# A change to a kernel

A Trainium2 kernel in Tile for eight cores. Each change is traced through the code before it is run; then its result is given, and at the end why.

## The inputs

From the reference program:

~~~python
D_MODEL = 1024
BATCH = 1
SEQ = 256
DEPTH = 2
HEAD_DIM = 64
FOX_HEADS = 8
SB_HEADS = 8
DIFF_HEADS = 4
DIFF_VDIM = 2 * HEAD_DIM
FOX_WIDTH = FOX_HEADS * HEAD_DIM
SB_WIDTH = SB_HEADS * HEAD_DIM
DIFF_QK_WIDTH = DIFF_HEADS * 2 * HEAD_DIM
DIFF_V_WIDTH = DIFF_HEADS * DIFF_VDIM
BRANCH_WIDTH = 512
N_BRANCHES = 3
Q_BLOCK = 128
FFN_DIM = 3584
N_EXPERTS = 8
TOP_K = 2
RMS_EPS = 1e-6
ALIBI_MAX_BIAS = 8.0
N_DENSE = (DEPTH + 1) // 2
N_MOE = DEPTH // 2
SPLIT_SIZES = (FOX_WIDTH, FOX_WIDTH, FOX_WIDTH, FOX_HEADS,
               SB_WIDTH, SB_WIDTH, SB_WIDTH,
               DIFF_QK_WIDTH, DIFF_QK_WIDTH, DIFF_V_WIDTH,
               N_BRANCHES * D_MODEL)
IN_DIM = sum(SPLIT_SIZES)
kernel_name = 'hybrid_fox_stickbreak_diffattn_moe_block'
_drawn_inputs = setup_float32
def setup_float32(seed: int = 0) -> dict:
    key = jax.random.key(0)
    ks = jax.random.split(key, 20)
    f32 = jnp.float32
    def nrm(k, shape, s):
        return jax.random.normal(k, shape, f32) * s
    return {
        'x': nrm(ks[0], (BATCH, SEQ, D_MODEL), 1.0),
        'c': nrm(ks[1], (BATCH, D_MODEL), 1.0),
        'w_ada': nrm(ks[2], (DEPTH, 2, D_MODEL, 3 * D_MODEL), D_MODEL ** -0.5),
        'b_ada': nrm(ks[3], (DEPTH, 2, 3 * D_MODEL), 0.01),
        'norm_g': 1.0 + nrm(ks[4], (DEPTH, 4, D_MODEL), 0.02),
        'w_in': nrm(ks[5], (DEPTH, D_MODEL, IN_DIM), D_MODEL ** -0.5),
        'fox_f_bias': 2.0 + nrm(ks[6], (DEPTH, FOX_HEADS), 0.5),
        'diff_lambda': nrm(ks[7], (DEPTH, 4, HEAD_DIM), 0.1),
        'diff_subln_g': 1.0 + nrm(ks[8], (DEPTH, DIFF_VDIM), 0.02),
        'w_branch': nrm(ks[9], (DEPTH, N_BRANCHES, BRANCH_WIDTH, D_MODEL), BRANCH_WIDTH ** -0.5),
        'w_out': nrm(ks[10], (DEPTH, D_MODEL, D_MODEL), D_MODEL ** -0.5),
        'ffn_w_gate': nrm(ks[11], (N_DENSE, D_MODEL, FFN_DIM), D_MODEL ** -0.5),
        'ffn_w_up': nrm(ks[12], (N_DENSE, D_MODEL, FFN_DIM), D_MODEL ** -0.5),
        'ffn_w_down': nrm(ks[13], (N_DENSE, FFN_DIM, D_MODEL), FFN_DIM ** -0.5),
        'moe_router': nrm(ks[14], (N_MOE, D_MODEL, N_EXPERTS), D_MODEL ** -0.5),
        'moe_w_gate': nrm(ks[15], (N_MOE, N_EXPERTS, D_MODEL, FFN_DIM), D_MODEL ** -0.5),
        'moe_w_up': nrm(ks[16], (N_MOE, N_EXPERTS, D_MODEL, FFN_DIM), D_MODEL ** -0.5),
        'moe_w_down': nrm(ks[17], (N_MOE, N_EXPERTS, FFN_DIM, D_MODEL), FFN_DIM ** -0.5),
    }
def setup_float32(seed=0):
    import zlib
    import numpy as np
    out = dict(_drawn_inputs(seed))
    spreads = {}
    factors = {}
    for name, (base, spread) in spreads.items():
        noise = np.random.default_rng([zlib.crc32(name.encode()), seed]).standard_normal(out[name].shape)
        drawn = base * np.exp(spread * noise) if base else spread * noise
        out[name] = __import__('jax').numpy.asarray(drawn.astype(out[name].dtype))
    for name, factor in factors.items():
        out[name] = (out[name] * factor).astype(out[name].dtype)
    return out
def setup_inputs():
    return {k: jnp.asarray(v).astype(jnp.bfloat16) for k, v in setup_float32(0).items()}
~~~

## The kernel

This version passes the check below. Parts that the changes do not touch are left out, as marked.

~~~python
import math
from concourse import mybir
import concourse.bass as bass
from concourse.masks import make_identity
from concourse.dve_ops import TENSOR_MUL_SAT
BF = mybir.dt.bfloat16
HF = mybir.dt.float16
F32 = mybir.dt.float32
AF = mybir.ActivationFunctionType
OP = mybir.AluOpType
AX = mybir.AxisListType
C8 = ("core_a", "core_b", "hbm")
G = [list(range(8))]
D = 1024
S = 256
NEG = -60000.0
FMAX = 3.4028234663852886e38
I32 = mybir.dt.int32
U32 = mybir.dt.uint32
ET = mybir.EngineType
def input_shard_spec():
    return {
# ... lines 23 to 33 left out
def kernel(tc, ins, outs):
# ... lines 35 to 39 left out
    LIMIT = 3.3
    def wload(o, i):
# ... lines 42 to 47 left out
        for q in range(len(last) - 1, -1, -1):
            if tot + last[q][1] > LIMIT:
                tc.add_manual_dep(ins_.ins, last[q][0].ins.name,
                                  mybir.DependencyInfo(mybir.DependencyClass.Sync, mybir.DependencyReason.DATA), reason="pace")
                break
            tot += last[q][1]
        last.append((ins_, cost))
        return ins_
    def after(a, b):
        tc.add_manual_dep(a.ins, b.ins.name,
                          mybir.DependencyInfo(mybir.DependencyClass.NoSync, mybir.DependencyReason.DATA), reason="order")
    PE, ACT, DVE = nc.tensor, nc.scalar, nc.vector
    WA, WB, WC = 8, 10, 4
    act = ACT.activation
    def table(f):
        ACT.preload_act_table(f)
    def exp_table():
        ACT.preload_act_table_set("natural_log_exp_and_others")
    with tc.sbuf_pool(name="const", bufs=1) as cp, tc.sbuf_pool(name="wgt", bufs=1) as wp, \
            tc.sbuf_pool(name="act", bufs=1) as ap, tc.sbuf_pool(name="sm", bufs=1) as sp, \
            tc.psum_pool(name="ps", bufs=1) as pp, \
            tc.manual_schedule(engines={ET.PE, ET.Activation, ET.DVE}):
        crow = cp.tile([8, 128], BF, name="crow")
        ACT.dma_start(out=crow[:], in_=ins["c"].rearrange("o (k p) -> (o k) p", p=128))
        prow = cp.tile([128, 128], BF, name="prow")
# ... lines 73 to 76 left out
        dlam = sp.tile([128, 2, 4, 64], BF, name="dlam", tag="spz")
        rout = cp.tile([128, 8, 8], BF, name="rout")
        exp_table()
        x_sb = ap.tile([128, 2, D], BF, name="x_sb", tag="yr")
        wload(x_sb[:, 0], ins["x"][0].rearrange("(t p) d -> p t d", p=128)[:, 0])
        def slot(nm):
            return wp.tile([128, 12032], BF, name=nm, tag="big", bufs=6)
        wada = {}
        slots = {n: slot(n) for n in ("adas", "mix0", "ffnf", "mix1", "ffnm0", "ffnm1")}
        adas = slots["adas"]
        wada00 = ap.tile([128, 3072], BF, name="wada00", tag="gm")
        def load_ada(l, h):
            i = 2 * l + h - 1
            t = (adas[:, 3072 * i:3072 * i + 3072] if i >= 0 else wada00[:]).rearrange("p (k f) -> p k f", k=8)
            src = ins["w_ada"][l, h].rearrange("(k p) f -> p k f", p=128)
            for q in range(4):
                wload(t[:, 2 * q:2 * q + 2], src[:, 2 * q:2 * q + 2])
            wada[l, h] = t
# ... lines 95 to 97 left out
        xo = ap.tile([32, D], BF, name="xo", tag="at")
        fb = cp.tile([128, 2], BF, name="fb")
        for l in range(2):
            nc.sync.dma_start(out=fb[:, l:l + 1], in_=ins["fox_f_bias"][l, bass.ds(pid_sp, 1)].unsqueeze(0).broadcast_to([128, 1]))
        identb = cp.tile([128, 128], BF, name="identb")
        make_identity(nc, identb[:])
        ident = cp.tile([128, 128], HF, name="ident")
        make_identity(nc, ident[:])
        def const(name, dt, v, n=128):
            t = cp.tile([128, n], dt, name=name)
            DVE.memset(t[:], v)
            return t
        def sel(t, step, op, fill, base, cm):
            nc.gpsimd.affine_select(out=t[:], in_=t[:], pattern=[[step, t.shape[-1]]], compare_op=op, fill=fill, base=base, channel_multiplier=cm)
# ... lines 112 to 121 left out
        big = ap.tile([128, 384], F32, name="big", tag="az")
        DVE.memset(big[:], 0.0)
        sgs = [ap.tile([128, 256], BF, name=f"sgs{i}") for i in range(2)]
        ats = [ap.tile([128, 256], BF, name=f"ats{i}") for i in range(4)]
# ... lines 126 to 129 left out
        sl = ap.tile([128, 4, 256], F32, name="sl", tag="oe")
        nc.gpsimd.iota(sl[:, 0, :], pattern=[[1, 256]], base=0, channel_multiplier=0, allow_small_or_imprecise_dtypes=True)
        sel(pctri, 1, OP.is_ge, 0.0, 0, -1)
        sel(cmask, -1, OP.is_ge, NEG, 0, 1)
# ... lines 134 to 136 left out
        iota = cp.tile([128, 512], HF, name="iota")
        nc.gpsimd.iota(iota[:], pattern=[[1, 512]], base=1, channel_multiplier=0, allow_small_or_imprecise_dtypes=True)
        iota8 = cp.tile([128, 8], F32, name="iota8")
        nc.gpsimd.iota(iota8[:], pattern=[[1, 8]], base=0, channel_multiplier=0, allow_small_or_imprecise_dtypes=True)
        def warm(n, w=512, bank=0):
            if n:
                t = pp.tile([128, 512], F32, name="warm", tag=f"bank{bank}")
                for _ in range(n):
                    PE.matmul(t[:, 0:w], ident[:], iotaz[:, 0:w], start=True, stop=True)
        W = {}
        def load_mixer(l):
            wi = ins["w_in"][l].rearrange("(k p) f -> p k f", p=128)
            hdp = pid_sp // 2
            sl_ = slots[f"mix{l}"]
            o = [0]
            def part(n, k):
                o[0] += n
                return sl_[:, o[0] - n:o[0]].rearrange("p (k f) -> p k f", k=k)
            t2 = part(3072, 8)
            t1 = part(3072, 8)
            t3 = part(3072, 8)
            tb = part(1024, 8)
            tb2 = part(512, 4)
            to = part(1024, 1)[:, 0, :]
            tf = part(8, 8)
            wload(tf, wi[:, :, bass.ds(pid_sp + 1536, 1)])
            def dpart(j, b):
                for q in range(2):
                    wload(t2[:, 4 * q:4 * q + 4, 128 * j:128 * j + 128], wi[:, 4 * q:4 * q + 4, bass.ds(hdp * 128 + b, 128)])
            def hpart(j, b):
                wload(t1[:, :, 64 * j:64 * j + 64], wi[:, :, bass.ds(pid_sp * 64 + b, 64)])
            dpart(0, 3080)
            dpart(1, 3592)
            for j, b in enumerate([0, 1544, 512, 2056]):
                hpart(j, b)
            dpart(2, 4104)
            hpart(4, 1024)
            hpart(5, 2568)
            for j in range(3):
                for q in range(2):
                    wload(t3[:, 4 * q:4 * q + 4, 128 * j:128 * j + 128], wi[:, 4 * q:4 * q + 4, bass.ds(pid_sp * 128 + 4616 + 1024 * j, 128)])
            wload(tb[0:64], ins["w_branch"][l, 0].rearrange("(r p) f -> p r f", p=64))
            wload(tb[64:128], ins["w_branch"][l, 1].rearrange("(r p) f -> p r f", p=64))
            wload(tb2, ins["w_branch"][l, 2].rearrange("(r p) f -> p r f", p=128))
            wload(to, ins["w_out"][l])
            W[l] = (t1, t2, tf, t3, tb, tb2, to)
        def gcol(j, f):
            return 128 * f + 512 * j
        def load_ffn(gsrc, usrc, dsrc, nm):
            sl_ = slots.pop(f"ffn{nm}", None) or slot(f"ffn{nm}")
            t = sl_[:, 0:7168].rearrange("p (k f) -> p k f", k=8)
            g = gsrc.rearrange("(k p) f -> p k f", p=128)
            u = usrc.rearrange("(k p) f -> p k f", p=128)
            for q in range(4):
                wload(t[:, 2 * q:2 * q + 2, 0:448], g[:, 2 * q:2 * q + 2, :])
                wload(t[:, 2 * q:2 * q + 2, 512:896], u[:, 2 * q:2 * q + 2, 0:384])
            wload(t[:, :, 448:512], u[:, :, 384:448])
            d = sl_[:, 7168:7168 + 4096].rearrange("p (k f) -> p k f", k=4)
            ds_ = dsrc[0:384].rearrange("(k p) f -> p k f", p=128)
            for q in range(3):
                wload(d[:, q:q + 1, :], ds_[:, q:q + 1, :])
            if nm == "f":
                wload(d[64:128, 3, :], dsrc[384:448, :])
            else:
                wload(d[:, 3, :], dsrc[320:448, :])
            return t, d
# ... lines 203 to 207 left out
        pc_ = pp.tile([128, 1024], BF, name="ppar", tag="bank5")
        PE.transpose(pc_[:, 0:8], crow[:], identb[0:8, 0:8])
        c_sb = cp.tile([128, 8], F32, name="c_sb")
        DVE.tensor_copy(c_sb[:], pc_[:, 0:8])
        cs = cp.tile([128, 8], F32, name="cs")
# ... lines 213 to 216 left out
        csil = cp.tile([128, 8, 2], BF, name="csil")
        DVE.tensor_copy(csil[:, :, 0], cs[:])
        DVE.tensor_tensor(csil[:, :, 1], cs[:], csil[:, :, 0], op=OP.subtract)
        ppar2 = pp.tile([128, 1024], BF, name="ppar2", tag="bank6")
        PE.transpose(ppar2[:, 0:128], prow[:], identb[:])
        par = cp.tile([128, 128], F32, name="par")
# ... lines 223 to 226 left out
        identf = cp.tile([8, 8], F32, name="identf")
        DVE.tensor_copy(identf[:], ident[0:8, 0:8])
        iotaz = cp.tile([128, 512], BF, name="iotaz")
        DVE.memset(iotaz[:], 0.0)
        def ada_mm(ps, i, l, h):
            w = wada[l, h]
            for t in range(3):
                for k in range(8):
                    PE.matmul(ps[:, 6 * i + 2 * t:6 * i + 2 * t + 2], w[:, k, 128 * t:128 * t + 128], csil[:, k, :], start=(k == 0), stop=(k == 7))
        def exchange(*parts):
            dsts = [p[0] for p in parts]
            with tc.collective(replica_groups=G, shared_outs=dsts, sems=len(parts)) as cc:
                sems = list(cc.sems)
                inc = [cc.remote_dma_broadcast_einops(d, s_, remote_sem=r, **{kind: pat}) for (d, s_, kind, pat), r in zip(parts, sems)]
                for d, r, n in zip(dsts, sems, inc):
                    cc.wait_inc(r, n, acquire=[d])
        def gather(dst, src, pattern):
            exchange((dst, src, "repeat", pattern))
        mods = {}
        ss = cp.tile([128, 2], F32, name="ss")
        rs0 = cp.tile([128, 2], F32, name="rs0")
        junk = ap.tile([128, D], F32, name="junk", tag="hev", bufs=2)
        xh = ap.tile([128, 2, D], HF, name="xh", tag="yb")
        def x_hat(t):
            act(junk[:], x_sb[:, t, :], AF.Square, accum_out=ss[:, t:t + 1])
            act(rs0[:, t:t + 1], ss[:, t:t + 1], AF.Ln, scale=1.0 / D, bias=eps[:])
            act(rs0[:, t:t + 1], rs0[:, t:t + 1], AF.Exp, scale=-0.5)
            DVE.tensor_scalar_mul(xh[:, t, :], x_sb[:, t, :], rs0[:, t:t + 1])
        x_hat(0)
        psa = pp.tile([128, 512], F32, name="ada00", tag="bank7")
        ada_mm(psa, 0, 0, 0)
        ar = cp.tile([128, 3], F32, name="adar00")
        DVE.tensor_reduce(ar[:], psa[:, 0:6].rearrange("p (t a) -> p t a", a=2), axis=AX.X, op=OP.add)
        m0 = cp.tile([128, 3], F32, name="m0")
        DVE.tensor_tensor(m0[:], ar[:], bada[:, 0, :], op=OP.add)
        M0 = cp.tile([128, 24], F32, name="M0")
# ... lines 263 to 265 left out
        XB = [0, 0, 0, 0, 1, 1, 1, 2]
        pxt = [pp.tile([128, 4, 256], HF, name=f"xt{b}", tag=f"bank{b}") for b in range(3)]
        for t in range(2):
            for k in range(8):
                PE.transpose(pxt[XB[k]][:, k % 4, 128 * t:128 * t + 128], xh[:, t, 128 * k:128 * k + 128], ident[:])
        half = DVE.snap(pid_dve % 2)
        hd = DVE.snap(pid_dve // 2)
        for h in (3, 2, 1, 0):
            DVE.tensor_scalar_mul(sl[:, h, :], sl[:, 0, :], float(2.0 ** (-8.0 * (h + 1) / 4)))
        def prep(l, h):
            m = mods[l, h]
            A = cp.tile([128, 8], F32, name=f"A{l}{h}")
            DVE.tensor_scalar_add(A[:], m[:, 8:16], 1.0)
            DVE.tensor_tensor(A[:], A[:], gall[:, l, 2 * h, :], op=OP.mult)
            GG = cp.tile([128, 8], F32, name=f"GG{l}{h}")
            DVE.tensor_tensor(GG[:], m[:, 16:24], gall[:, l, 2 * h + 1, :], op=OP.mult)
            return A, m[:, 0:8], GG
        mp = {(0, 0): prep(0, 0)}
        nlam = cp.tile([128, 2], F32, name="nlam")
        hT = ap.tile([128, 8, S], HF, name="hT0", tag="hev", bufs=2)
        A, B, _ = mp[0, 0]
        for k in range(8):
            src = pxt[XB[k]][:, k % 4, :]
            if XB[k] != 1:
                DVE.tensor_scalar(hT[:, k, :], src, A[:, k:k + 1], B[:, k:k + 1], op0=OP.mult, op1=OP.add)
            else:
                act(hT[:, k, :], src, AF.Identity, scale=A[:, k:k + 1], bias=B[:, k:k + 1])
        mb = cp.tile([128, 256], HF, name="mb")
        DVE.tensor_tensor(mb[:], big[:, bass.ds(128 - half * 128, 256)], sl[:].rearrange("p a b -> p (a b)")[:, bass.ds(hd * 256, 256)], op=OP.add)
        nfb = cp.tile([128, 2], F32, name="nfb")
        DVE.tensor_scalar_mul(nfb[:], fb[:], -1.0)
        xT = cp.tile([128, 8, 32], F32, name="xT")
        sxx = cp.tile([128, 32], F32, name="sxx")
        msm = cp.tile([128, 3, 3], F32, name="msm")
        M3 = cp.tile([128, 3, 24], F32, name="M3")
        rout32 = cp.tile([128, 8, 8], F32, name="rout32")
        rB = cp.tile([8, 1], F32, name="rB")
        def small_setup():
            pt = pp.tile([128, 1024], BF, name="xot", tag="bank6")
            for k in range(8):
                PE.transpose(pt[:, 32 * k:32 * k + 32], xo[:, 128 * k:128 * k + 128], identb[0:32, 0:32])
            DVE.tensor_copy(xT[:].rearrange("p k t -> p (k t)"), pt[:, 0:256])
            own_squares()
            DVE.tensor_copy(rout32[:], rout[:])
        def own_squares():
            sq = sp.tile([128, 8, 32], BF, name="sqx", tag="vd")
            act(sq[:], xT[:], AF.Square)
            st = pp.tile([128, 512], F32, name="stx", tag="bank7")
            for k in range(8):
                PE.matmul(st[:, 0:32], oneD[:], sq[:, k, :], start=(k == 0), stop=(k == 7))
            DVE.tensor_copy(sxx[:], st[:, 0:32])
        LM = [(0, 1), (1, 0), (1, 1)]
        def later_mods(*which):
            n = len(which)
            a = LM.index(which[0])
            ps = pp.tile([128, 512], F32, name="adas", tag=f"bank{5 if n == 1 else 7}")
            for i, (l, h) in enumerate(which):
                ada_mm(ps, i, l, h)
            r = cp.tile([128, 3 * n], F32, name=f"adarr{n}")
            DVE.tensor_reduce(r[:], ps[:, 0:6 * n].rearrange("p (t a) -> p t a", a=2), axis=AX.X, op=OP.add)
            DVE.tensor_tensor(msm[:, a:a + n, :].rearrange("p a t -> p (a t)"), r[:], bada[:, 1 + a:1 + a + n, :].rearrange("p a t -> p (a t)"), op=OP.add)
            MM = cp.tile([128, 8, 3 * n], F32, name=f"MM{n}")
            def prepare():
                DVE.tensor_copy(M3[:, a:a + n, :].rearrange("p a (r t) -> p a r t", t=3), MM[:].rearrange("p r (a t) -> p a r t", t=3))
                for i, w in enumerate(which):
                    mods[w] = M3[:, a + i, :]
                    mp[w] = prep(*w)
            return prepare, (MM[:], msm[:, a:a + n, :].rearrange("p a t -> p (a t)"), "repeat", "R p t -> S p R t")
        def bk(v):
            return v.unsqueeze(2).broadcast_to([128, 8, 32])
        def bt(v):
            return v.unsqueeze(1).broadcast_to([128, 8, 32])
        def rsqrt_ms(o, i):
            act(o, i, AF.Ln, bias=eps[:])
            act(o, o, AF.Exp, scale=-0.5)
        def chain(yps, l, h, nxt, MM=None, warms=(0, 0)):
            y3 = yps.rearrange("p (k t) -> p k t", t=32)
            sqy = sp.tile([128, 8, 32], BF, name="sqy", tag="kT")
            act(sqy[:], y3, AF.Square)
            yg = sp.tile([128, 8, 32], F32, name="yg")
            DVE.tensor_tensor(yg[:], y3, bk(mp[l, h][2][:]), op=OP.mult)
            st = pp.tile([128, 512], F32, name="st", tag="bank7")
            for k in range(8):
                PE.matmul(st[:, 0:32], oneD[:], sqy[:, k, :], start=(k == 0), stop=(k == 7))
            r = sp.tile([128, 32], F32, name="rstd")
            if nxt is not None:
                xy = sp.tile([128, 8, 32], BF, name="xy", tag="dk")
                DVE.tensor_tensor(xy[:], xT[:], yg[:], op=OP.mult)
                sgg = sp.tile([128, 8, 32], BF, name="sgg", tag="qT")
                act(sgg[:], yg[:], AF.Square)
                st2 = pp.tile([128, 512], F32, name="st2", tag="bank1")
# ... lines 357 to 360 left out
            if nxt is None:
                rsqrt_ms(r[:], st[:, 0:32])
                DVE.tensor_tensor(yg[:], yg[:], bt(r[:]), op=OP.mult)
                xb = sp.tile([128, 8, 32], BF, name="xb", tag="dk")
# ... lines 365 to 367 left out
            xa = sp.tile([128, 8, 32], F32, name="xa")
            ya_ = sp.tile([128, 8, 32], F32, name="yga")
            A, B, _ = mp[nxt]
            DVE.tensor_tensor(xa[:], xT[:], bk(A[:]), op=OP.mult)
            DVE.tensor_tensor(ya_[:], yg[:], bk(A[:]), op=OP.mult)
            q = sp.tile([128, 32], F32, name="qs")
# ... lines 374 to 377 left out
            r2 = sp.tile([128, 32], F32, name="rstd2")
# ... lines 379 to 382 left out
            if nxt == (1, 1):
                pl = pp.tile([128, 512], F32, name="pl", tag="bank6")
                for k in range(8):
                    PE.matmul(pl[0:8, 0:32], rout32[:, k, :], xa[:, k, :], start=(k == 0), stop=(k == 7))
            hx = sp.tile([128, 8, 32], F32, name="hx", tag="yga")
            hm = sp.tile([128, 8, 32], HF, name="hm", tag="vs")
# ... lines 389 to 392 left out
            if nxt == (1, 1):
                lgo = sp.tile([8, 32], F32, name="lgo")
                DVE.tensor_tensor(lgo[:], pl[0:8, 0:32], r2[0:8, :], op=OP.mult)
                DVE.tensor_scalar_add(lgo[:], lgo[:], rB[:])
            ev = ap.tile([128, 8, S], HF, name="hev", tag="hev", bufs=2)
            parts = [(ev[:, c].rearrange("p k (r t) -> p k r t", t=32), hm[:, c], "repeat", "R p k t -> S p k R t") for c in H2]
            if nxt == (1, 1):
                lga = sp.tile([8, 8, 32], F32, name="lga")
                parts.insert(0, (lga[:], lgo[:], "repeat", "R p t -> S p R t"))
            exchange(*parts)
            DVE.tensor_tensor(yg[:], yg[:], bt(r[:]), op=OP.mult)
            DVE.tensor_tensor(xT[:], xT[:], yg[:], op=OP.add)
            if MM is not None:
                MM()
                prb = pp.tile([128, 512], F32, name="prb", tag="bank6")
                for k in range(8):
                    PE.matmul(prb[0:8, 0:1], rout32[:, k, :], M3[:, 2, k:k + 1], start=(k == 0), stop=(k == 7))
                DVE.tensor_copy(rB[:], prb[0:8, 0:1])
            if nxt == (1, 1):
                return ev, lga
            warm(warms[1])
            own_squares()
            warm(warms[0])
            return ev, lga
        def reduce_y(yacc, between=None, warms=0, wbank=0):
            yb = ap.tile([128, 8, 8, 32], HF, name="yb")
            for i in range(4):
                eng = DVE.tensor_copy if i % 2 == 0 else ACT.copy
                eng(yb[:].rearrange("p s k t -> p k s t")[:, 2 * i:2 * i + 2], yacc[i][:].rearrange("p (k s t) -> p k s t", k=2, t=32))
            yr = ap.tile([128, 8, 256], HF, name="yr")
            parts = [(yr[:], yb[:].rearrange("p s k t -> p s (k t)"), "rearrange", "R p S f -> S p R f")]
            res = None
            if between is not None:
                res, part = between()
                parts.append(part)
            exchange(*parts)
            if between is not None:
                small_setup()
            warm(warms, bank=wbank)
            py = pp.tile([128, 512], F32, name="pyr", tag="bank6")
            for r in range(8):
                PE.matmul(py[:, 0:256], ident[:], yr[:, r, :], start=(r == 0), stop=(r == 7))
            return py[:, 0:256], res
        def accs():
            return [pp.tile([128, 512], F32, name=f"yacc{i}", tag=f"bank{2 + i}") for i in range(4)]
        def lambdas():
            for l in range(2):
                lam_init = 0.8 - 0.6 * math.exp(-0.3 * l)
                pr = sp.tile([128, 2, 64], F32, name="pr")
                dv = dlam[:, l].rearrange("p (a b) f -> p a b f", b=2)
                DVE.tensor_tensor(pr[:], dv[:, :, 0, :], dv[:, :, 1, :], op=OP.mult)
                s2 = sp.tile([128, 2], F32, name="s2")
                DVE.tensor_reduce(s2[:], pr[:], axis=AX.X, op=OP.add)
                act(s2[:], s2[:], AF.Exp)
                DVE.tensor_tensor(nlam[:, l:l + 1], s2[:, 1:2], s2[:, 0:1], op=OP.subtract)
                DVE.tensor_scalar_add(nlam[:, l:l + 1], nlam[:, l:l + 1], -lam_init)
        def mixer(l, hT):
            t1, t2, tf, t3, tb, tb2, to = W[l]
            lam_init = 0.8 - 0.6 * math.exp(-0.3 * l)
            def bank(b, name, dt=F32):
                return pp.tile([128, 512 if dt == F32 else 1024], dt, name=name, tag=f"bank{b}")
            def acc(o, lhs, rhs):
                for k in range(8):
                    PE.matmul(o, lhs(k), rhs(k), start=(k == 0), stop=(k == 7))
            def mm(o, a, b, start=False, stop=False):
                PE.matmul(o, a, b, start=start, stop=stop, skip_group_check=True)
            def hk(k):
                return hT[:, k, :]
            def acc2(*groups):
                for h4 in range(2):
                    for gi, (o, lhs, rhs) in enumerate(groups):
                        for k in range(4 * h4, 4 * h4 + 4):
                            PE.matmul(o, lhs(k), rhs(k), start=(gi == 0 and k == 0), stop=(k == 7), skip_group_check=True)
            pf = bank(7, "pf")
            pd = bank(2, "pd")
            acc2((pd[:, 0:256], lambda k: t2[:, k, 0:128], hk), (pd[:, 256:512], lambda k: t2[:, k, 128:256], hk))
            acc2((pf[:, 0:1], lambda k: hT[:, k, 0:128], lambda k: tf[:, k, :]), (pf[:, 1:2], lambda k: hT[:, k, 128:256], lambda k: tf[:, k, :]))
            f1 = sp.tile([128, 2], F32, name="f1")
            DVE.tensor_scalar(f1[:], pf[:, 0:2], -1.0, nfb[:, l:l + 1], op0=OP.mult, op1=OP.add)
            f2 = sp.tile([128, 2], F32, name="f2")
            act(f2[:], f1[:], AF.Abs)
            act(f2[:], f2[:], AF.Exp, scale=-1.0)
            act(f2[:], f2[:], AF.Ln, bias=1.0)
            if l == 0:
                lambdas()
            sf = sp.tile([128, 2], F32, name="sf")
            DVE.scalar_tensor_tensor(sf[:], f1[:], 0.0, f2[:], op0=OP.max, op1=OP.add)
            sfh = sp.tile([128, 2, 2], HF, name="sfh")
            DVE.tensor_copy(sfh[:, 0, :], sf[:])
            DVE.tensor_tensor(sfh[:, 1, :], sf[:], sfh[:, 0, :], op=OP.subtract)
            dq = sp.tile([128, 128], HF, name="dq")
            DVE.tensor_scalar_mul(dq[:], pd[:, bass.ds(half * 128, 128)], 0.125)
            nsf = sp.tile([128, 4, 128], HF, name="nsf")
            DVE.tensor_copy(nsf[:], sfh[:].rearrange("p a t -> p (a t)").unsqueeze(2).broadcast_to([128, 4, 128]))
            dk = sp.tile([128, 256], HF, name="dk")
            ACT.copy(dk[:], pd[:, 256:512])
            pq = bank(0, "pq")
            acc(pq[:, 0:256], lambda k: t1[:, k, 0:128], hk)
            qT = sp.tile([128, 256], HF, name="qT")
            DVE.tensor_scalar_mul(qT[:], pq[:, 0:256], 0.125)
            pD = [bank(5 + j, f"pD{j}") for j in range(2)]
            for j in range(2):
                mm(pD[j][:, 0:256], dq[64 * j:64 * j + 64, :], dk[64 * j:64 * j + 64, :], start=True)
            for j in range(2):
                mm(pD[j][:, 0:256], ident[:], mb[:], stop=True)
            mx = sp.tile([128, 4], F32, name="mx")
            sm = sp.tile([128, 4], F32, name="sm")
            rc = sp.tile([128, 4], F32, name="rc")
            pde = sp.tile([128, 2, 256], HF, name="pde")
            for j in range(2):
                DVE.tensor_reduce(mx[:, 2 + j:3 + j], pD[j][:, 0:256], axis=AX.X, op=OP.max, negate=True)
            acc(pq[:, 256:512], lambda k: t1[:, k, 128:256], hk)
            kT = sp.tile([128, 256], HF, name="kT")
# ... lines 506 to 512 left out
            dgd = sp.tile([128, 2, 128], HF, name="dgd")
# ... lines 514 to 530 left out
            az = sp.tile([128, 384], F32, name="az")
# ... lines 532 to 543 left out
            vd = sp.tile([128, 2, 128], HF, name="vd")
            DVE.tensor_copy(vd[:].rearrange("p a b -> p (a b)"), pv[:, 0:256])
            eTd = sp.tile([128, 256], HF, name="eTd")
            DVE.tensor_copy(eTd[:], pTd[:, 0:256])
            acc(pvs[:, 128:256], lambda k: hT[:, k, 128:256], lambda k: t1[:, k, 256:384])
            spz = sp.tile([128, 384], F32, name="spz")
            DVE.scalar_tensor_tensor(spz[:], pz[:, 0:384], 0.0, az[:], op0=OP.max, op1=OP.add)
            pe = sp.tile([128, 384], HF, name="pe")
# ... lines 552 to 559 left out
            vs = sp.tile([128, 2, 128], HF, name="vs")
            ACT.copy(vs[:].rearrange("p a b -> p (a b)"), pvs[:, 0:256])
            DVE.reciprocal(rc[:, 0:2], sm[:, 0:2])
            dgf = sp.tile([128, 2, 128], HF, name="dgf")
            for j in range(2):
                DVE.tensor_scalar_mul(dgf[:, j, :], ident[:], rc[:, j:j + 1])
            dsq = sp.tile([128, 128], F32, name="dsq")
            dss = sp.tile([128, 1], F32, name="dss")
# ... lines 568 to 574 left out
            ae = sp.tile([128, 384], HF, name="ae")
            act(ae[:], pz[:, 0:384], AF.Exp)
            table(AF.Sigmoid)
            eT = sp.tile([128, 384], HF, name="eT")
            DVE.tensor_copy(eT[:], pTf[:, 0:384])
            odn = sp.tile([128, 128], HF, name="odn")
# ... lines 581 to 584 left out
            pot = bank(1, "pot", HF)
            PE.transpose(pot[:, 0:128], odn[:], ident[:])
            mm(po[64:128, 0:256], vs[:, 0, 64:128], ae[:, 0:256], start=True)
            mm(po[64:128, 128:256], vs[:, 1, 64:128], ae[:, 256:384], stop=True)
            od = sp.tile([128, 128], HF, name="od")
            DVE.tensor_scalar(od[:], pot[:, 0:128], subgf[:, l:l + 1], 1.0 - lam_init, op0=OP.mult, op1=OP.mult)
            oex = ap.tile([128, 3072], HF, name="oex", tag="oe")
            oed = oex[:, 0:1024].rearrange("p (r f) -> p r f", r=8)
            oe = oex[:, 1024:3072].rearrange("p (r f) -> p r f", r=8)
            osl = sp.tile([128, 256], HF, name="osl")
            DVE.tensor_copy(osl[:], po[:, 0:256])
            parts = [(oed, od[:], "repeat", "R p f -> S p R f"), (oe, osl[:], "repeat", "R p f -> S p R f")]
            ready = None
            if l == 0:
                ready, part = later_mods((0, 1))
                parts.append(part)
            exchange(*parts)
            pgA = bank(0, "pgA")
            pgB = bank(7, "pgB")
            gm = ap.tile([128, 1536], F32, name="gm", tag="gm")
# ... lines 605 to 623 left out
            mb_ = sp.tile([128, 256], HF, name="mgb", tag="eTd")
            DVE.tensor_tensor(mb_[:], mg[:, 0, :], mg[:, 1, :], op=OP.add)
            if ready is not None:
                ready()
            ya = accs()
            for j in range(8):
                PE.matmul(ya[j // 2][:, 256 * (j % 2):256 * (j % 2) + 256], to[:, 128 * j:128 * j + 128], mb_[:], start=True, stop=True)
            return ya
        ffnw = load_ffn(ins["ffn_w_gate"][0], ins["ffn_w_up"][0], ins["ffn_w_down"][0], "f")
        ya = mixer(0, hT)
        load_mixer(1)
        moew = [load_ffn(ins["moe_w_gate"][0, e], ins["moe_w_up"][0, e], ins["moe_w_down"][0, e], f"m{e}") for e in range(8)]
        py, MM = reduce_y(ya, lambda: later_mods((1, 0), (1, 1)), warms=5)
        hh, _ = chain(py, 0, 0, (0, 1), MM, warms=(3, WB))
        table(AF.Silu)
        ya = accs()
        at = ap.tile([128, 4, S], HF, name="at", tag="at")
        wt, wd = ffnw
        def fdown(f):
            p0 = 64 if f == 3 else 0
            for j in range(8):
                PE.matmul(ya[j // 2][:, 256 * (j % 2):256 * (j % 2) + 256], wd[p0:128, f, 128 * j:128 * j + 128], at[p0:128, f, :],
                          start=(f == 0 and j % 2 == 0), stop=(f == 3), skip_group_check=True)
        for f in range(4):
            pg = pp.tile([128, 512], F32, name="pgu", tag=f"bank{f % 2}")
# ... lines 649 to 653 left out
            if f == 0:
                for q in range(4):
                    j = q % 2
                    for k in range(4 * (q // 2), 4 * (q // 2) + 4):
                        PE.matmul(pg[:, 256 * j:256 * j + 256], wt[:, k, 512 * j:512 * j + 128], hh[:, k, :], start=(q == 0 and k == 0), stop=(k == 7), skip_group_check=True)
            up = pg[64:128, 0:256] if f == 3 else pg[:, 256:512]
            sg = sp.tile([128, 256], F32, name="sg", tag=["az", "spz"][f % 2])
            act(sg[p0:128, :], pg[0:128 - p0, 0:256], AF.Silu)
            DVE.tensor_tensor(at[p0:128, f, :], sg[p0:128, :], up, op=OP.mult)
            if f > 0:
                fdown(f - 1)
        fdown(3)
        exp_table()
        py, _ = reduce_y(ya, warms=WA)
        hT, _ = chain(py, 0, 1, (1, 0), warms=(3, WB))
        ya = mixer(1, hT)
        py, _ = reduce_y(ya, warms=WA)
        hh, lga = chain(py, 1, 0, (1, 1), warms=(3, WB))
        gu = [pp.tile([128, 512], F32, name=f"gu{i}", tag=f"bank{i}") for i in range(2)]
        ya = accs()
        for i in range(2):
            DVE.memset(gu[i][:], 0.0)
        table(AF.Silu)
        for q in range(3):
            ACT.copy(ya[q][:], iotaz[:])
        warm(4, bank=6)
        prt = pp.tile([128, 512], F32, name="prt", tag="bank7")
        lgf = lga[:].rearrange("p r t -> p (r t)")
        for t in range(2):
            PE.transpose(prt[:, 8 * t:8 * t + 8], lgf[:, 128 * t:128 * t + 128], identf[:])
        hTok = ap.tile([128, 2, D], HF, name="hTok", tag="yr")
        warm(2, bank=6)
        ptk = [pp.tile([128, 1024], HF, name="ptk", tag=f"bank{6 + t}") for t in range(2)]
# ... lines 687 to 692 left out
        lg = sp.tile([128, 2, 8], F32, name="lg")
        DVE.tensor_copy(lg[:].rearrange("p a b -> p (a b)"), prt[:, 0:16])
        m8 = sp.tile([128, 2, 8], F32, name="m8")
        mi = sp.tile([128, 2, 8], U32, name="mi")
# ... lines 697 to 699 left out
        z2 = sp.tile([128, 2], F32, name="z2")
        DVE.tensor_tensor(z2[:], m8[:, :, 1], m8[:, :, 0], op=OP.subtract)
        mf = sp.tile([128, 2, 2], F32, name="mf")
        DVE.tensor_copy(mf[:], mi[:, :, 0:2])
        iob = iota8[:].unsqueeze(1).broadcast_to([128, 2, 8])
        isk = [sp.tile([128, 2, 8], HF, name=f"is{a}") for a in range(2)]
        for a in range(2):
            DVE.tensor_tensor(isk[a][:], iob, mf[:, :, a:a + 1].broadcast_to([128, 2, 8]), op=OP.is_equal)
        mk = sp.tile([128, 2, 8], HF, name="mk")
        DVE.tensor_tensor(mk[:], isk[0][:], isk[1][:], op=OP.add)
        lt = [sp.tile([128, 2, 8], HF, name=f"lt{a}") for a in range(2)]
# ... lines 711 to 719 left out
        ci = sp.tile([1, 8], I32, name="ci")
        DVE.tensor_scalar_max(ci[:], pos[0:1, 16:24], 1.0)
        slot1 = sp.tile([128, 2, 8], F32, name="slot1")
        poss = sp.tile([128, 32], F32, name="poss")
# ... lines 724 to 730 left out
        P = {}
        def onehot(e):
            P[e] = ap.tile([128, 2, 256], BF, name="P", tag="P", bufs=2)
            for t in range(2):
                DVE.tensor_scalar(P[e][:, t, :], iota[:, 0:256], slot1[:, t, e:e + 1], None, op0=OP.is_equal)
# ... lines 736 to 738 left out
        _, cnt[ET.DVE] = nc.values_load_multi_w_load_instructions(ci[0:1, :], engines=[ET.DVE], min_val=1, max_val=256, skip_runtime_bounds_check_because=why)
        def shapes(e):
            c = cnt[ET.PE][e]
            PE.move_shape([PE.shape_register(e)], [[(1, c)]])
            c = cnt[ET.Activation][e]
            ACT.move_shape([ACT.shape_register(e), ACT.shape_register(8 + e)], [[(1, c)], [(1, c), (256, 2)]])
            c = cnt[ET.DVE][e]
            DVE.move_shape([DVE.shape_register(e), DVE.shape_register(8 + e)], [[(1, c), (256, 2)], [(1, c)]])
        def dmm(e, o, w, r, **k):
            g = PE.shape_register(e)
            PE.matmul(o.shape_from_register(g), w, r.shape_from_register(g), skip_group_check=True, **k)
        hTg = {}
        def gather_e(e, h_):
            if h_ == 0:
                shapes(e)
                hTg[e] = ap.tile([128, 8, 256], BF, name="hTg", tag="hev", bufs=2)
            for q in range(2):
                gp = pp.tile([128, 512], F32, name="gp", tag=f"bank{6 + q}")
# ... lines 757 to 775 left out
        oi = sp.tile([1, 8], I32, name="oi")
        DVE.tensor_copy(poss[:], pos[:, 0:32])
        DVE.tensor_scalar_min(oi[:], poss[0:1, 24:32], 512.0)
        def offsets():
            _, o_ = nc.values_load_multi_w_load_instructions(oi[0:1, :], engines=[ET.Activation, ET.DVE], min_val=0, max_val=512, skip_runtime_bounds_check_because="clamped to 512 above")
            off.extend(o_)
        def packing():
            w12 = sp.tile([128, 2, 2], F32, name="w12")
            DVE.tensor_scalar(w12[:, 0, :], z2[:], -0.5, 0.5, op0=OP.mult, op1=OP.add)
            DVE.tensor_scalar(w12[:, 1, :], z2[:], 0.5, 0.5, op0=OP.mult, op1=OP.add)
            pse = sp.tile([128, 2, 8], F32, name="pse")
            DVE.scalar_tensor_tensor(pse[:], poss[:, 0:16].rearrange("p (a b) -> p a b", a=2), 1.0, poss[:, 24:32].unsqueeze(1).broadcast_to([128, 2, 8]), op0=OP.add, op1=OP.add)
            ps12 = sp.tile([128, 2, 2], F32, name="ps12")
            for a in range(2):
                pm = sp.tile([128, 2, 8], F32, name="pm", bufs=2)
                DVE.tensor_tensor(pm[:], pse[:], isk[a][:], op=OP.mult)
                DVE.tensor_reduce(ps12[:, a, :], pm[:], axis=AX.X, op=OP.add)
            ps.extend([ps12, w12])
        Cmb = ap.tile([128, 4, 256], HF, name="Cmb", tag="at")
        pcx = []
        def combine_cols(t):
            if t == 0:
                pcx.append(ap.tile([128, 2, 2, 512], HF, name="pc", tag="yb"))
            pc = pcx[0][:, t]
            for a in range(2):
                DVE.tensor_scalar(pc[:, a, :], iota[:], ps[0][:, a, t:t + 1], ps[1][:, a, t:t + 1], op0=OP.is_equal, op1=OP.mult)
            DVE.tensor_tensor(pc[:, 0, :], pc[:, 0, :], pc[:, 1, :], op=OP.add)
        def combine_rows():
            pcs = pp.tile([128, 1024], HF, name="pcs", tag="bank6")
            for t in range(2):
                for s_ in range(4):
                    PE.transpose(pcs[:, 256 * s_ + 128 * t:256 * s_ + 128 * t + 128], pcx[0][:, t, 0, 128 * s_:128 * s_ + 128], ident[:])
            ACT.copy(Cmb[:].rearrange("p a b -> p (a b)"), pcs[:])
        yT = [ap.tile([128, 4, 768], HF, name=f"yT{i}", tag=["oe", "gm"][i]) for i in range(2)]
# ... lines 810 to 822 left out
        def down(e, f):
            for j in (0, 1, 4, 5, 6, 7, 2, 3):
                dmm(e, ya[j // 2][:, 256 * (j % 2):256 * (j % 2) + 256], moew[e][1][:, f, 128 * j:128 * j + 128], ats[f][:],
                    start=(f == 0 and j % 2 == 0), stop=(f == 3))
        def evac(e, half_):
            for q in (half_, 2 + half_):
                o = yT[q // 2][:, 2 * (q % 2):2 * (q % 2) + 2, bass.ds(off[e], 256)]
                (DVE.tensor_copy if q < 2 else ACT.copy)(o, ya[q][:].rearrange("p (a b) -> p a b", a=2))
        def slots_to_rows(s_):
            pt = pp.tile([128, 1024], HF, name="yst", tag=f"bank{[6, 7, 2, 3][s_]}")
            for j in range(8):
                PE.transpose(pt[:, 128 * j:128 * j + 128], yT[j // 4][:, j % 4, 128 * s_:128 * s_ + 128], ident[:])
            for q in range(2):
                (DVE.tensor_copy if q == 0 else ACT.copy)(yS[s_ // 2][:, s_ % 2, 512 * q:512 * q + 512], pt[:, 512 * q:512 * q + 512])
        def to_tokens(s_):
            for j in range(8):
                PE.matmul(yt[j // 2][:, 256 * (j % 2):256 * (j % 2) + 256], yS[s_ // 2][:, s_ % 2, 128 * j:128 * j + 128], Cmb[:, s_, :],
                          start=(s_ == 0 and j % 2 == 0), stop=(s_ == 3), skip_group_check=True)
# ... lines 841 to 867 left out
        yS.append(ap.tile([128, 2, D], HF, name="yS0", tag="yb"))
# ... lines 869 to 874 left out
        yt = [pp.tile([128, 512], F32, name=f"ytok{i}", tag=f"bank{b}") for i, b in enumerate([0, 1, 6, 7])]
        to_tokens(0)
        to_tokens(1)
        yS.append(ap.tile([128, 2, D], HF, name="yS1", tag="hev", bufs=2))
# ... lines 879 to 883 left out
        py, _ = reduce_y(yt, warms=12, wbank=4)
        xb = chain(py, 1, 1, None)
        po = pp.tile([128, 1024], BF, name="pout", tag="bank0")
# ... lines 887 to 889 left out
        ob = sp.tile([128, 256], BF, name="ob", tag="vd")
        DVE.tensor_copy(ob[:], po[:, 0:256])
        oall = ap.tile([128, 8, 256], BF, name="oall", tag="hev", bufs=2)
# ... lines 893 to 897 left out
~~~

## The check

Each version is built for the chip and then run in the instruction-level simulator with its race detector on. The run must end, and the outputs must be finite and agree with the reference within bounds. A version can fail by a data race, a semaphore race, a deadlock, NaN or inf, wrong values, a read of memory that it has not written, or a refusal by the build. The simulator fills memory that was never written with NaN and refuses most reads of bytes that still belong to an earlier tile. Tile gives a tile its slot at its first write; tiles of one tag take their slots in the order in which the code first writes them, while other ready work may be reordered; a deadlock over slots is found when the kernel is built.

## Change 1, to the kernel above

~~~diff
--- before.py
+++ after.py
@@ -57,7 +57,7 @@
         tc.add_manual_dep(a.ins, b.ins.name,
                           mybir.DependencyInfo(mybir.DependencyClass.NoSync, mybir.DependencyReason.DATA), reason="order")
     PE, ACT, DVE = nc.tensor, nc.scalar, nc.vector
-    WA, WB, WC = 8, 10, 4
+    WA = 12
     act = ACT.activation
     def table(f):
         ACT.preload_act_table(f)
@@ -138,11 +138,14 @@
         nc.gpsimd.iota(iota[:], pattern=[[1, 512]], base=1, channel_multiplier=0, allow_small_or_imprecise_dtypes=True)
         iota8 = cp.tile([128, 8], F32, name="iota8")
         nc.gpsimd.iota(iota8[:], pattern=[[1, 8]], base=0, channel_multiplier=0, allow_small_or_imprecise_dtypes=True)
-        def warm(n, w=512, bank=0):
-            if n:
-                t = pp.tile([128, 512], F32, name="warm", tag=f"bank{bank}")
-                for _ in range(n):
-                    PE.matmul(t[:, 0:w], ident[:], iotaz[:, 0:w], start=True, stop=True)
+        def warm(n, bank=0, on=None):
+            on = iotaz[:] if on is None else on
+            w = 1
+            for d in on.shape[1:]:
+                w *= d
+            t = pp.tile([128, 512], F32, name="warm", tag=f"bank{bank}")
+            for _ in range(n):
+                PE.matmul(t[:, 0:w], ident[:], on, start=True, stop=True)
         W = {}
         def load_mixer(l):
             wi = ins["w_in"][l].rearrange("(k p) f -> p k f", p=128)
@@ -270,8 +273,6 @@
                 PE.transpose(pxt[XB[k]][:, k % 4, 128 * t:128 * t + 128], xh[:, t, 128 * k:128 * k + 128], ident[:])
         half = DVE.snap(pid_dve % 2)
         hd = DVE.snap(pid_dve // 2)
-        for h in (3, 2, 1, 0):
-            DVE.tensor_scalar_mul(sl[:, h, :], sl[:, 0, :], float(2.0 ** (-8.0 * (h + 1) / 4)))
         def prep(l, h):
             m = mods[l, h]
             A = cp.tile([128, 8], F32, name=f"A{l}{h}")
@@ -280,8 +281,20 @@
             GG = cp.tile([128, 8], F32, name=f"GG{l}{h}")
             DVE.tensor_tensor(GG[:], m[:, 16:24], gall[:, l, 2 * h + 1, :], op=OP.mult)
             return A, m[:, 0:8], GG
-        mp = {(0, 0): prep(0, 0)}
+        mp = {}
         nlam = cp.tile([128, 2], F32, name="nlam")
+        def lambdas(l):
+            lam_init = 0.8 - 0.6 * math.exp(-0.3 * l)
+            pr = sp.tile([128, 2, 64], F32, name="pr")
+            dv = dlam[:, l].rearrange("p (a b) f -> p a b f", b=2)
+            DVE.tensor_tensor(pr[:], dv[:, :, 0, :], dv[:, :, 1, :], op=OP.mult)
+            s2 = sp.tile([128, 2], F32, name="s2")
+            DVE.tensor_reduce(s2[:], pr[:], axis=AX.X, op=OP.add)
+            act(s2[:], s2[:], AF.Exp)
+            DVE.tensor_tensor(nlam[:, l:l + 1], s2[:, 1:2], s2[:, 0:1], op=OP.subtract)
+            DVE.tensor_scalar_add(nlam[:, l:l + 1], nlam[:, l:l + 1], -lam_init)
+        lambdas(0)
+        mp[0, 0] = prep(0, 0)
         hT = ap.tile([128, 8, S], HF, name="hT0", tag="hev", bufs=2)
         A, B, _ = mp[0, 0]
         for k in range(8):
@@ -290,6 +303,8 @@
                 DVE.tensor_scalar(hT[:, k, :], src, A[:, k:k + 1], B[:, k:k + 1], op0=OP.mult, op1=OP.add)
             else:
                 act(hT[:, k, :], src, AF.Identity, scale=A[:, k:k + 1], bias=B[:, k:k + 1])
+        for h in (3, 2, 1, 0):
+            DVE.tensor_scalar_mul(sl[:, h, :], sl[:, 0, :], float(2.0 ** (-8.0 * (h + 1) / 4)))
         mb = cp.tile([128, 256], HF, name="mb")
         DVE.tensor_tensor(mb[:], big[:, bass.ds(128 - half * 128, 256)], sl[:].rearrange("p a b -> p (a b)")[:, bass.ds(hd * 256, 256)], op=OP.add)
         nfb = cp.tile([128, 2], F32, name="nfb")
@@ -307,8 +322,10 @@
             DVE.tensor_copy(xT[:].rearrange("p k t -> p (k t)"), pt[:, 0:256])
             own_squares()
             DVE.tensor_copy(rout32[:], rout[:])
+        sqx = []
         def own_squares():
             sq = sp.tile([128, 8, 32], BF, name="sqx", tag="vd")
+            sqx.append(sq[:])
             act(sq[:], xT[:], AF.Square)
             st = pp.tile([128, 512], F32, name="stx", tag="bank7")
             for k in range(8):
@@ -402,17 +419,17 @@
             exchange(*parts)
             DVE.tensor_tensor(yg[:], yg[:], bt(r[:]), op=OP.mult)
             DVE.tensor_tensor(xT[:], xT[:], yg[:], op=OP.add)
+            if nxt == (1, 1):
+                return ev, lga
+            warm(warms[1], on=hm[:, 4:8])
+            own_squares()
             if MM is not None:
                 MM()
                 prb = pp.tile([128, 512], F32, name="prb", tag="bank6")
                 for k in range(8):
                     PE.matmul(prb[0:8, 0:1], rout32[:, k, :], M3[:, 2, k:k + 1], start=(k == 0), stop=(k == 7))
                 DVE.tensor_copy(rB[:], prb[0:8, 0:1])
-            if nxt == (1, 1):
-                return ev, lga
-            warm(warms[1])
-            own_squares()
-            warm(warms[0])
+            warm(warms[0], on=sqx[-1])
             return ev, lga
         def reduce_y(yacc, between=None, warms=0, wbank=0):
             yb = ap.tile([128, 8, 8, 32], HF, name="yb")
@@ -421,6 +438,7 @@
                 eng(yb[:].rearrange("p s k t -> p k s t")[:, 2 * i:2 * i + 2], yacc[i][:].rearrange("p (k s t) -> p k s t", k=2, t=32))
             yr = ap.tile([128, 8, 256], HF, name="yr")
             parts = [(yr[:], yb[:].rearrange("p s k t -> p s (k t)"), "rearrange", "R p S f -> S p R f")]
+            warm(warms, bank=wbank, on=yb[:, 7].rearrange("p k t -> p (k t)"))
             res = None
             if between is not None:
                 res, part = between()
@@ -428,24 +446,12 @@
             exchange(*parts)
             if between is not None:
                 small_setup()
-            warm(warms, bank=wbank)
             py = pp.tile([128, 512], F32, name="pyr", tag="bank6")
             for r in range(8):
                 PE.matmul(py[:, 0:256], ident[:], yr[:, r, :], start=(r == 0), stop=(r == 7))
             return py[:, 0:256], res
         def accs():
             return [pp.tile([128, 512], F32, name=f"yacc{i}", tag=f"bank{2 + i}") for i in range(4)]
-        def lambdas():
-            for l in range(2):
-                lam_init = 0.8 - 0.6 * math.exp(-0.3 * l)
-                pr = sp.tile([128, 2, 64], F32, name="pr")
-                dv = dlam[:, l].rearrange("p (a b) f -> p a b f", b=2)
-                DVE.tensor_tensor(pr[:], dv[:, :, 0, :], dv[:, :, 1, :], op=OP.mult)
-                s2 = sp.tile([128, 2], F32, name="s2")
-                DVE.tensor_reduce(s2[:], pr[:], axis=AX.X, op=OP.add)
-                act(s2[:], s2[:], AF.Exp)
-                DVE.tensor_tensor(nlam[:, l:l + 1], s2[:, 1:2], s2[:, 0:1], op=OP.subtract)
-                DVE.tensor_scalar_add(nlam[:, l:l + 1], nlam[:, l:l + 1], -lam_init)
         def mixer(l, hT):
             t1, t2, tf, t3, tb, tb2, to = W[l]
             lam_init = 0.8 - 0.6 * math.exp(-0.3 * l)
@@ -466,6 +472,10 @@
             pf = bank(7, "pf")
             pd = bank(2, "pd")
             acc2((pd[:, 0:256], lambda k: t2[:, k, 0:128], hk), (pd[:, 256:512], lambda k: t2[:, k, 128:256], hk))
+            dq = sp.tile([128, 128], HF, name="dq")
+            DVE.tensor_scalar_mul(dq[:], pd[:, bass.ds(half * 128, 128)], 0.125)
+            dk = sp.tile([128, 256], HF, name="dk")
+            ACT.copy(dk[:], pd[:, 256:512])
             acc2((pf[:, 0:1], lambda k: hT[:, k, 0:128], lambda k: tf[:, k, :]), (pf[:, 1:2], lambda k: hT[:, k, 128:256], lambda k: tf[:, k, :]))
             f1 = sp.tile([128, 2], F32, name="f1")
             DVE.tensor_scalar(f1[:], pf[:, 0:2], -1.0, nfb[:, l:l + 1], op0=OP.mult, op1=OP.add)
@@ -473,23 +483,17 @@
             act(f2[:], f1[:], AF.Abs)
             act(f2[:], f2[:], AF.Exp, scale=-1.0)
             act(f2[:], f2[:], AF.Ln, bias=1.0)
-            if l == 0:
-                lambdas()
+            pq = bank(0, "pq")
+            acc(pq[:, 0:256], lambda k: t1[:, k, 0:128], hk)
+            qT = sp.tile([128, 256], HF, name="qT")
+            DVE.tensor_scalar_mul(qT[:], pq[:, 0:256], 0.125)
             sf = sp.tile([128, 2], F32, name="sf")
             DVE.scalar_tensor_tensor(sf[:], f1[:], 0.0, f2[:], op0=OP.max, op1=OP.add)
             sfh = sp.tile([128, 2, 2], HF, name="sfh")
             DVE.tensor_copy(sfh[:, 0, :], sf[:])
             DVE.tensor_tensor(sfh[:, 1, :], sf[:], sfh[:, 0, :], op=OP.subtract)
-            dq = sp.tile([128, 128], HF, name="dq")
-            DVE.tensor_scalar_mul(dq[:], pd[:, bass.ds(half * 128, 128)], 0.125)
             nsf = sp.tile([128, 4, 128], HF, name="nsf")
             DVE.tensor_copy(nsf[:], sfh[:].rearrange("p a t -> p (a t)").unsqueeze(2).broadcast_to([128, 4, 128]))
-            dk = sp.tile([128, 256], HF, name="dk")
-            ACT.copy(dk[:], pd[:, 256:512])
-            pq = bank(0, "pq")
-            acc(pq[:, 0:256], lambda k: t1[:, k, 0:128], hk)
-            qT = sp.tile([128, 256], HF, name="qT")
-            DVE.tensor_scalar_mul(qT[:], pq[:, 0:256], 0.125)
             pD = [bank(5 + j, f"pD{j}") for j in range(2)]
             for j in range(2):
                 mm(pD[j][:, 0:256], dq[64 * j:64 * j + 64, :], dk[64 * j:64 * j + 64, :], start=True)
@@ -593,6 +597,8 @@
             oe = oex[:, 1024:3072].rearrange("p (r f) -> p r f", r=8)
             osl = sp.tile([128, 256], HF, name="osl")
             DVE.tensor_copy(osl[:], po[:, 0:256])
+            if l == 0:
+                lambdas(1)
             parts = [(oed, od[:], "repeat", "R p f -> S p R f"), (oe, osl[:], "repeat", "R p f -> S p R f")]
             ready = None
             if l == 0:
@@ -633,8 +639,8 @@
         ya = mixer(0, hT)
         load_mixer(1)
         moew = [load_ffn(ins["moe_w_gate"][0, e], ins["moe_w_up"][0, e], ins["moe_w_down"][0, e], f"m{e}") for e in range(8)]
-        py, MM = reduce_y(ya, lambda: later_mods((1, 0), (1, 1)), warms=5)
-        hh, _ = chain(py, 0, 0, (0, 1), MM, warms=(3, WB))
+        py, MM = reduce_y(ya, lambda: later_mods((1, 0), (1, 1)), warms=7)
+        hh, _ = chain(py, 0, 0, (0, 1), MM, warms=(5, 6))
         table(AF.Silu)
         ya = accs()
         at = ap.tile([128, 4, S], HF, name="at", tag="at")
@@ -665,10 +671,10 @@
         fdown(3)
         exp_table()
         py, _ = reduce_y(ya, warms=WA)
-        hT, _ = chain(py, 0, 1, (1, 0), warms=(3, WB))
+        hT, _ = chain(py, 0, 1, (1, 0), warms=(5, 6))
         ya = mixer(1, hT)
         py, _ = reduce_y(ya, warms=WA)
-        hh, lga = chain(py, 1, 0, (1, 1), warms=(3, WB))
+        hh, lga = chain(py, 1, 0, (1, 1), warms=(5, 6))
         gu = [pp.tile([128, 512], F32, name=f"gu{i}", tag=f"bank{i}") for i in range(2)]
         ya = accs()
         for i in range(2):
~~~

### Trace

1. Hunks in diff order.
 - `WA, WB, WC` becomes `WA = 12`.
 - `warm` loses its width argument and gains `on`, a moving operand; it writes PSUM tag `bank{bank}`.
 - The ALiBi scaling of `sl` moves below the `hT` evacuation.
 - `lambdas` becomes `lambdas(l)`, defined early; `lambdas(0)` runs before `prep(0, 0)`. It touches `dlam`, `pr`, `s2`, `nlam`.
 - `own_squares` records its `sq` tile (tag `vd`) in `sqx`.
 - In `chain`, `MM()` and `prb` (bank6) move below `own_squares`, and the warms read `hm[:, 4:8]` and `sqx[-1]`.
 - In `reduce_y`, the warms move before the exchange and read `yb[:, 7]`.
 - In `mixer`, `dq`, `dk`, `pq` and `qT` move up; the old `lambdas()` goes; `lambdas(1)` is added after `osl` when l == 0.
 - Warm counts change at the call sites.

2. `warm`: are the operands legal? For `hm[:, 4:8]` the free shape is 4 x 32, so w = 128; for `sqx[-1]` it is 8 x 32 = 256; for `yb[:, 7]` rearranged it is 256; for `iotaz` it is 512. Each is at most 512 fp32, which the Trainium skill's PSUM page gives as one bank. The stationary `ident` is HF, and the moving data is HF or BF; the old warm already paired HF with the BF `iotaz`. The printed calls `warm(4, bank=6)` and `warm(2, bank=6)` fit the new signature. Every printed n is above zero, so each warm tile gets a write. Uses of `WB` or `WC` in left-out lines cannot be judged.

3. Who writes the new warm operands? `hm` is written in left-out lines of `chain`, but `exchange(*parts)` already sends it before the warm, so its bytes exist by then. `sqx[-1]` is appended inside the `own_squares()` call directly above, and `act(sq[:], xT[:], AF.Square)` fills all of [128, 8, 32]. `yb` is filled by four copies: i = 0 writes k 0-1, i = 1 k 2-3, i = 2 k 4-5, i = 3 k 6-7, each for all eight s, so `yb[:, 7]` is complete. Results go to bank 0, or bank 4 for `yt`, and are never read.

4. Do the warm banks collide with live tiles? In `reduce_y(ya, ...)` the accumulators hold banks 2-5 and the warm takes bank 0, last used by `pgA` in the mixer or `pgu` in the dense FFN. With `yt` in banks 0, 1, 6 and 7, `wbank=4` takes the bank of the evacuated `ya[2]`. These are separate tiles under one tag, so release precedes the write. This closes.

5. `MM()` after `own_squares`: `own_squares` needs `xT`, updated just above by `DVE.tensor_tensor(xT[:], xT[:], yg[:], ...)`, and uses bank7, whose `st` fed `r` earlier. `prb` takes bank6 after `py` was read at the top of `chain`. `mp[1, 0]` and `rB` are first needed in later chains. For `nxt == (1, 1)`, `MM` is None at the printed call, so the early return skips nothing.

6. `sl` scaling: the loop h = 3, 2, 1, 0 reads row 0 and overwrites it last. `mb` reads `sl` after the loop, still in DVE program order. Nothing between touches `sl`.

7. Mixer moves: `dq` and `dk` read `pd` after the first `acc2`, which closes both 256-column halves with `stop=(k == 7)`. `qT` reads `pq[:, 0:256]` after its own `acc`. The second `acc2` writes bank 7, not bank 2. Tag `dk` was last `xy` and tag `qT` last `sgg`, both of the previous chain with finished readers. `mb` and `nfb` exist. No new reader precedes its writer.

8. `lambdas(0)` early: `dlam` is read on DVE, `s2` goes through ACT `Exp` with the exp table loaded, and `nlam[:, 0:1]` is written long before the mixer. Its DMA sits in left-out lines; if it is ahead of this point, Tile orders it by access. `pr` and `s2` are single-slot tags reused by `lambdas(1)` after their readers finish. No difficulty here.

9. `lambdas(1)` late: what slot does `dlam` occupy at that time? The line is `dlam = sp.tile([128, 2, 4, 64], BF, name="dlam", tag="spz")`, 1024 bytes per partition, in the pool `tc.sbuf_pool(name="sm", bufs=1)`. Tag `spz` therefore has one slot. The mixer creates `spz = sp.tile([128, 384], F32, name="spz")`, whose default tag is also `spz`. Its first write is `DVE.scalar_tensor_tensor(spz[:], pz[:, 0:384], 0.0, az[:], ...)`.

10. Order of DVE work for l == 0 in the changed code: `lambdas(0)` reads `dlam[:, 0]`; mixer writes `sf`, `sfh`, `nsf`, `vd`, `eTd`; then comes the first write of `spz`; later `rc`, `dgf`, `eT`, `od`, `osl`; then `lambdas(1)` with `DVE.tensor_tensor(pr[:], dv[:, :, 0, :], dv[:, :, 1, :], op=OP.mult)`, where `dv` is `dlam[:, 1]`. Before the change both reads of `dlam` stood ahead of the `spz` write, at `if l == 0: lambdas()`.

11. Can the `spz` write get the slot? A tile's release depends on all its accessors, so the release of `dlam` waits for the multiply in `lambdas(1)`. That multiply is on DVE, and `tc.manual_schedule(engines={ET.PE, ET.Activation, ET.DVE})` covers DVE, so its written order is the order to be kept. The `spz` write waits for the release, and the release waits for an instruction behind that write on the same queue. The manual schedule keeps DVE's written order, so nothing behind can overtake. The wait is a cycle.

12. Could another path break the cycle? A second slot would, but no `bufs` is given on either `spz` tile and the pool default is 1. Moving the multiply ahead would need DVE reordering, which the manual schedule excludes. A stale read would need the slot to be handed over before the last reader, which the release rule prevents. The cycle does not depend on data or timing.

13. Weighing: the slot cycle on tag `spz` between the mixer's `spz` write and `lambdas(1)`'s read of `dlam` holds on every schedule that keeps DVE order, and it should be met while the kernel is built, before any value is computed. The warm operands, bank choices and the moved `MM()` show no fault. The forecast is a deadlock over the slot.

Verdict before the run: it deadlocks (chance of passing: 4 in 100).

### Result

The version deadlocked.

~~~text
concourse.bass_interp.DeadlockException: Deadlock detected!
Tile spz_533 (needed by I-534, InstTensorScalarPtr from kernel.py::554) is waiting for a slot of tag 'spz' (without tag= or offset=, a tile's tag is its name) of pool 'sm' (bufs=1); all of that tag's slots are held by dlam_122.
Tile ffnm2_749 (needed by I-750, InstDMACopy from kernel.py::46) is waiting for a slot of tag 'big' of pool 'wgt' (bufs=6); all of that tag's slots are held by adas_127, ffnf_129, ffnm0_131, ffnm1_132, mix0_128, mix1_130.
If the tiles on a line above must be live at the same time, raise bufs= for their tag or give some of them another tag.
Core 0, ins I-541, InstMatmult from kernel.py::464 deadlocked waiting for instruction I-534, InstTensorScalarPtr from kernel.py::554 to complete in instruction I-541
Core 0, ins I-542, InstMatmult from kernel.py::464 deadlocked waiting for instruction I-534, InstTensorScalarPtr from kernel.py::554 to complete in instruction I-542
Core 0, ins I-542, InstMatmult from kernel.py::464 deadlocked waiting for instruction I-541, InstMatmult from kernel.py::464 to start in instruction I-542
Core 0, ins I-543, InstMatmult from kernel.py::464 deadlocked waiting for instruction I-541, InstMatmult from kernel.py::464 to start in instruction I-543
Core 0, ins I-546, InstReciprocal from kernel.py::566 deadlocked waiting for instruction I-534, InstTensorScalarPtr from kernel.py::554 to start in instruction I-546
Core 0, ins I-548, InstTensorScalarPtr from kernel.py::569 deadlocked waiting for instruction I-546, InstReciprocal from kernel.py::566 to complete in instruction I-548
Core 0, ins I-549, InstTensorScalarPtr from kernel.py::569 deadlocked waiting for instruction I-546, InstReciprocal from kernel.py::566 to complete in instruction I-549
Core 0, ins I-549, InstTensorScalarPtr from kernel.py::569 deadlocked waiting for i
~~~

## Trying a fix

Steps 9 to 11 found it: `spz_533`, needed by I-534, waits for tag `spz` in pool `sm` (bufs=1), held by `dlam_122`. `lambdas(1)` must read `dlam` before that write; moving its call there needs no added SBUF. The `ffnm2_749` wait on `big` likely follows.

~~~diff
--- before.py
+++ after.py
@@ -551,4 +551,6 @@
             DVE.tensor_copy(eTd[:], pTd[:, 0:256])
             acc(pvs[:, 128:256], lambda k: hT[:, k, 128:256], lambda k: t1[:, k, 256:384])
+            if l == 0:
+                lambdas(1)
             spz = sp.tile([128, 384], F32, name="spz")
             DVE.scalar_tensor_tensor(spz[:], pz[:, 0:384], 0.0, az[:], op0=OP.max, op1=OP.add)
@@ -598,6 +600,4 @@
             osl = sp.tile([128, 256], HF, name="osl")
             DVE.tensor_copy(osl[:], po[:, 0:256])
-            if l == 0:
-                lambdas(1)
             parts = [(oed, od[:], "repeat", "R p f -> S p R f"), (oe, osl[:], "repeat", "R p f -> S p R f")]
             ready = None
~~~

The last read of `dlam` now stands ahead of the `spz` write on DVE, so the slot can be released. The `Exp` in `lambdas(1)` also falls before `table(AF.Sigmoid)`, and its inputs come from earlier DVE work, so no new cycle arises. No tile is added. The remaining risk is a second fault that the deadlock hid, in the multi-dimensional warm operands or in left-out lines; the odds still favour a pass. Chance of passing: 87 in 100.

The patched version passed the check.

The run confirms that the slot cycle is gone and that no second fault fails the check; the patched version was not run on a chip. The patch cures the fault. It gives up the late place of `lambdas(1)`, just before the exchange: its multiply, reduce and ACT `Exp` now stand ahead of the `spz` write. Another place to mend is `dlam`'s line, with a tag of its own at the cost of SBUF.

## Why change 1 failed

The rule, from the code and the message, is that a tag in a pool with `bufs=1` has one slot unless its tiles give their own `bufs`, and its holder gives that slot up only after its last access. Before the change, `lambdas()` read both halves of `dlam` ahead of the mixer's `spz` write.

On a chip. The build stops while the instructions are being ordered, so no program exists and nothing reaches a chip.

The trace in hindsight. The forecast was right, by the true cause. Steps 9 to 11 decided it, and they hold. Recounted, `dlam` is 2 x 4 x 64 x 2 = 1024 bytes per partition, as stated.

Step 7 is false for the first trip: "Tag `dk` was last `xy` and tag `qT` last `sgg`". At l = 0 no `chain` has run, so the mixer's own tiles are the first printed holders; the statement holds at l = 1. Its conclusion is unharmed.

Step 2 (`WB`, `WC`), step 3 (`hm`) and step 8 (the `dlam` load) rested on left-out lines. The patched version keeps the moved warms as the change wrote them, and it passed the check.

To carry over. When a change delays the last read of a tile that shares a single-slot tag, find the first write of the next tile of that tag, default names included, and check that no read of the old tile has to wait for that write, whether because it stands behind the write on an engine that keeps the written order or through a chain of other instructions.
